# A change to a kernel

A Trainium2 kernel in raw Bass. Each change is traced through the code before it is run; then its result is given, and at the end why.

## The inputs

From the reference program:

~~~python
D_MODEL = 1024
BATCH = 1
SEQ = 256
DEPTH = 2
HEAD_DIM = 64
ATTN_SCALE = HEAD_DIM ** -0.5
SWA_HEADS = D_MODEL // 128
SWA_KV_HEADS = SWA_HEADS // 4
SWA_GROUP = SWA_HEADS // SWA_KV_HEADS
SWA_WINDOW = 128
SWA_BLOCK = 128
SC_WIDTH = D_MODEL // 2
SC_KSIZE = 3
MOBA_HEADS = D_MODEL // 128
MOBA_BLOCK = 256
MOBA_TOPK = 3
MOBA_QCHUNK = 32
N_ALIBI_HEADS = SWA_HEADS + MOBA_HEADS
FFN_HIDDEN = -(-8 * D_MODEL // (3 * 256)) * 256
ALPHA = (2 * DEPTH) ** 0.25
BETA = (8 * DEPTH) ** -0.25
LN_EPS = 1e-5
A_Q = SWA_HEADS * HEAD_DIM
A_KV = SWA_KV_HEADS * HEAD_DIM
C_QKV = MOBA_HEADS * HEAD_DIM
PROJ_SIZES = (A_Q, A_KV, A_KV,
              SC_WIDTH, SC_WIDTH, SC_WIDTH,
              C_QKV, C_QKV, C_QKV,
              D_MODEL, D_MODEL, D_MODEL)
PROJ_SPLITS = tuple(int(s) for s in np.cumsum(PROJ_SIZES)[:-1])
PROJ_WIDTH = int(sum(PROJ_SIZES))
GRID_W = 64
CTX_LEN = 256
N_MIXERS = 2
N_A_LAYERS = (DEPTH + 1) // 2
N_B_LAYERS = DEPTH // 2
CHUNK = 64
def setup_inputs(seed=0):
    out = dict(first_inputs(seed))
    for name, value in second_inputs(seed + 1).items():
        if name != "x":
            out[name + "_2"] = value
    return out
def setup_inputs(seed=0):
    import zlib
    import numpy as np
    out = dict(_drawn_inputs(seed))
    spreads = {}
    factors = {'attn_sinks': 8.0,
     'norm_mix_g_2': 5.526,
     'norm_ffn_g_2': 5.124,
     'final_norm_g_2': 2.714,
     'mlstm_conv_b_2': 8.0,
     'mlstm_igate_b_2': 8.0,
     'mlstm_head_norm_g_2': 8.0,
     'ret_group_norm_g_2': 8.0}
    for name, (base, spread) in spreads.items():
        noise = np.random.default_rng([zlib.crc32(name.encode()), seed]).standard_normal(out[name].shape)
        drawn = base * np.exp(spread * noise) if base else spread * noise
        out[name] = jnp.asarray(drawn.astype(out[name].dtype))
    for name, factor in factors.items():
        out[name] = (out[name] * factor).astype(out[name].dtype)
    return out
~~~

## The kernel

This version passes the check below. Parts that the changes do not touch are left out, as marked.

~~~python
import concourse.bass as bass
from concourse import mybir
from contextlib import ExitStack
F32 = mybir.dt.float32
U32 = mybir.dt.uint32
ALU = mybir.AluOpType
ACT = mybir.ActivationFunctionType
X_AXIS = mybir.AxisListType.X
P = 128
D = 1024
KT = D // P
SEQ = 256
# ... lines 13 to 17 left out
HEADS = 8
HD = 64
SCALE = HD ** -0.5
SLOPES = [2.0 ** (-8.0 * (i + 1.0) / 16) for i in range(16)]
HALF = 512
# ... lines 23 to 35 left out
class BankPlan:
    REL, EV, TICK, HOLD = "rel", "ev", "tick", "hold"
# ... lines 38 to 76 left out
    def full(self, stage, key, i=0):
        _, v, per, _, _ = self.units[stage, key]
        return i * per + v
# ... lines 80 to 92 left out
def view(ap, *dims):
    names = "abcd"[:len(dims)]
    return ap.rearrange(f"p ({' '.join(names)}) -> p {' '.join(names)}", **dict(zip(names[1:], dims[1:])))
def spread(ap, n):
    return ap.unsqueeze(2).to_broadcast([ap.shape[0], ap.shape[1], n])
# ... lines 98 to 105 left out
    banks = (("A", (5, 6)), ("B", (3, 7)), ("C", (1, 2)), ("D", (4,)))
    return [banks[i] for i in (2, 0, 1, 3)] if q in RUNS else banks
STREAMS = 2
CTX, LAT = 0, 1
DV = D // HEADS
CONV_TAPS = 5
GROUPS = EXPERTS // 4
SPLIT = D // 4
def fwd_col(jt, it):
    return (0, 512, 896, 1152)[jt] + P * (it - jt)
def bwd_col(jt, it):
    return {(0, 0): 0, (0, 2): 128, (0, 3): 256, (1, 0): 384, (1, 1): 512, (1, 2): 640, (1, 3): 768,
            (2, 2): 896, (3, 2): 1024, (3, 3): 1152}[jt, it]
SEEN = [[(0,), (0, 1), (0, 1, 2), (0, 1, 2, 3)], [(0, 1), (1,), (0, 1, 2, 3), (0, 1, 3)]]
COL = [fwd_col, bwd_col]
BEFORE0 = [("o", 0, 0), ("o", 0, 1)]
BESIDE0 = {0: [("o", 0, 2), ("o", 0, 3)], 1: [("v", 1, 0)], 2: [("v", 1, 1)], 3: [("v", 1, 2)], 4: [("v", 1, 3)],
           5: [("o", 1, 0)], 6: [("o", 1, 1)], 7: [("o", 1, 2)]}
BEHIND0 = [("o", 1, 3)]
BESIDE1 = {0: [("kv", 6)], 1: [("kv", 7)], 2: [("g", 0, 2)], 4: [("g", 0, 3)], 6: [("g", 1, 2)],
           8: [("g", 1, 3)]}
def streams_of(layer):
    return (CTX, LAT) if layer == 0 else (LAT,)
def streams_back(layer, g):
    return (LAT, CTX) if layer == 0 and g == GROUPS - 1 else streams_of(layer)
def out_steps(tiles):
    R, last, steps = BankPlan.REL, tiles[-1], []
    for t in tiles:
        if t != tiles[0]:
            steps += [("rT", t - 1, 0), ("rT", t - 1, 1)]
        steps += [("wo", 0, t)] + [R] * (t == last) + [("wo", 1, t)] + [R] * (t == last)
    return steps + [("rT", last, 0), ("rT", last, 1), ("lgT",)]
def half_panel(kind, i):
    steps = []
    for name, _ in unit_banks(i):
        steps += [(kind, i, name)] + [BankPlan.TICK] * (name == "A")
    return steps + [BankPlan.REL] * (i % 2)
def unit_banks(i):
    banks = (("A", (5, 6)), ("B", (3, 7)), ("C", (1, 2)), ("D", (4,)))
    return [banks[n] for n in (2, 0, 1, 3)] if i == 0 else banks
def plan_second(banks):
    R = BankPlan.REL
    hT = [("hT", s, m) for s in (CTX, LAT) for m in range(4)]
    mix0 = list(hT)
    for i in range(4):
# ... lines 151 to 163 stand in the diff
    for m in (2, 3):
        banks.release[banks.stage_panels["mix0"][0] + m] = (banks.full("mix0", ("h", HEADS - 1, 3)), 0, 0)
    plan_moe(banks, 0)
    mix1 = [("hT", LAT, m) for m in range(4)]
    for n in range(2):
        mix1 += [("q", n, 0), ("q", n, 1), R] + [("hT", CTX, m) for m in range(4) if n == 0]
    for i in range(6):
        mix1 += half_panel("kv", i)
    for h in range(HEADS + 1):
        if h < HEADS:
            mix1 += [("s", h, 0), ("s", h, 1)]
        for key in BESIDE1.get(h, ()):
            mix1 += half_panel("kv", key[1]) if key[0] == "kv" else [key] + [R] * (key[2] == 3)
        if h:
            mix1 += [("o", h - 1)]
    mix1 += [("yT", m) for m in range(4)]
    mix1 += out_steps((2, 3))
    banks.plan("mix1", mix1)
    banks.release[banks.stage_panels["mix1"][0] + 4] = (banks.full("mix1", ("o", HEADS - 1)), 0, 0)
# ... lines 183 to 192 left out
    return (kind, e) in ((("y", 0),) if layer == 0 else (("g", 1), ("u", 1)))
def quads(layer, e):
    return (layer, e) == (1, 0)
def plan_moe(banks, layer):
    R, EV = BankPlan.REL, BankPlan.EV
# ... lines 198 to 203 left out
    for kind, e in expert_steps(layer):
        if kind == "t":
            turned = [("t", e)]
        elif kind in "guy":
# ... lines 208 to 221 left out
def second_block(nc, ctx, banks, I, K, out, S):
# ... lines 223 to 226 left out
    ring, arena, ht, x, c, lnp, const, st = (S[n] for n in ("ring", "arena", "ht", "x", "c", "lnp", "const", "st"))
# ... lines 228 to 230 left out
    psum, pe_done, panel_in = S["psum"], S["pe_done"], S["panel_in"]
# ... lines 232 to 242 left out
    qk = view(arena[:, 0:4096], KT, 2 * SEQ)
    va = view(arena[:, 4096:8224], 4, HEADS, DV + 1)
    og = view(arena[:, 8224:12320], 4, D)
# ... lines 246 to 251 left out
    m_diag = view(arena[:, 12832:13856], 2, HALF)
    yt = view(arena[:, 13856:14880], 2, 4, DV)
# ... lines 254 to 256 left out
    wbuf = [[ring[:, m, 0:1280], ring[:, m, 1280:2560]] for m in (2, 3)]
    o_late = view(S["spare"][:, :], 4, HALF)
    wg32, wg = view(arena[:, 15936:16192], KT, 32), view(lnp[:, 1, :], KT, P)
    m_neg = [view(lnp[:, 1, :], 2, HALF), view(arena[:, 14880:15904], 2, HALF)]
    head_rows = nc.dram_tensor("head_rows", (64, HALF), F32, kind="Internal").ap()
    aT = view(ring[:, 2, 2560:2816], 4, 64)
    em = view(arena[:, 16160:16320], 4, 40)
    head_ss, r2 = view(st[:, 32:64], 4, HEADS), st[:, 64:72]
# ... lines 265 to 331 left out
    Q = {n: sem(n) for n in names}
    gb_in = sem("gb_in")
    mods_rows = S["mods_rows"]
    rows_saved, rows_in = sem("rows_saved"), [sem(f"rows_in_{b}") for b in range(2)]
# ... lines 336 to 339 left out
    def sync(sp, load_panel):
# ... lines 341 to 347 left out
        def experts(layer):
# ... lines 349 to 361 left out
            for kind, e in rest[:3] + [("u", 1) if layer else ("y", 0)] + rest[3:]:
                rows = rows_of(kind, e)
                if besides(layer, kind, e):
                    sp.wait_ge(pe_done, banks.full(f"mix{layer}", ("lgT",)))
# ... lines 366 to 374 left out
                if (layer, kind, e) == (1, "y", 0):
                    sp.wait_ge(pe_done, banks.full("mix1", ("yT", 3)))
# ... lines 377 to 409 left out
    def gpsimd(pool):
# ... lines 411 to 420 left out
        pool.dma_start(lnp[:, 0, :], I["mlstm_head_norm_g_2"].to_broadcast([P, D])).then_inc(Q["gain_loaded"], 16)
# ... lines 422 to 425 left out
        for h in range(HEADS):
            if h == 1:
                pool.wait_ge(pe_done, banks.full("mix0", ("aT",)))
            elif h:
                pool.wait_ge(Q["exp_w_ready"], h - 1)
            pool.dma_start(m_neg[h % 2], by_head[:, :, h, :].to_broadcast([P, 2, HALF])).then_inc(rows_in[h % 2], 16)
        pool.wait_ge(pe_done, banks.full("mix0", ("o", 1, 3)))
        for s in (CTX, LAT):
            pool.dma_start(gb[:, s, :], mods_rows[0, 1 - s:2 - s, 0:D].to_broadcast([P, D])).then_inc(gb_in, 16)
        pool.wait_ge(Q["gain_free"], 1)
        pool.dma_start(lnp[:, 0, :], I["ret_group_norm_g_2"].to_broadcast([P, D])).then_inc(Q["gain_loaded"], 16)
        pool.dma_start(logg, I["ret_decay_logit_2"].rearrange("a b h -> a (b h)").to_broadcast([P, 16])
                       ).then_inc(Q["decay_loaded"], 16)
        pool.wait_ge(pe_done, banks.full("mix1", ("hT", CTX, 3)))
        pool.dma_start(arena[:, 12288:14848], K["ret"]).then_inc(Q["ret_loaded"], 16)
        pool.dma_start(arena[:, 14848:15360], K["rope"]).then_inc(Q["ret_loaded"], 16)
        pool.wait_ge(pe_done, banks.full("mix1", ("g", 1, 3)))
        pool.dma_start(gb[:, LAT, :], mods_rows[1, 0:1, 0:D].to_broadcast([P, D])).then_inc(gb_in, 16)
        pool.wait_ge(pe_done, banks.full("exp1", ("g", 1)))
        pool.dma_start(c[:, 0, :], I["final_norm_g_2"].rearrange("(a d) -> a d", a=1).to_broadcast([P, D])
                       ).then_inc(Q["gain_loaded"], 16)
    def tensor(pe):
        mm, panel, state, transposes = nc.tensor.matmul, S["panel"], S["state"], S["transposes"]
        open_bank, wait_emptied = S["open_bank"], S["wait_emptied"]
# ... lines 450 to 501 left out
        bank = open_bank(pe, "mix0", ("gr",))
# ... lines 503 to 506 left out
        bank = open_bank(pe, "mix0", ("rb",))
# ... lines 508 to 536 left out
        def beside(stage, keys):
            for key in keys:
                if key[0] == "kv":
                    key_value(key[1])
                    continue
                if key[2] == (2 if key[0] == "g" else 0):
                    state["beside"] = panel(0, HALF)
                project(stage, [(key[2], key)], state["beside"], hT)
        beside("mix0", BEFORE0)
        wait_emptied(pe, "mix0", ("rb",))
        bank = open_bank(pe, "mix0", ("rbb",))
        mm(bank[:, 0:64], one_col[0:EXPERTS, :].to_broadcast([EXPERTS, P]), rt_diag[:, :, :, :].rearrange("p a b c -> p (a b c)"),
           start=True, stop=True).then_inc(pe_done, 1)
        pe.wait_ge(Q["rows_ready"], 1)
        bank = open_bank(pe, "mix0", ("aT",))
        for m, rows in enumerate((gate_rows, b_rows)):
            for t in range(4):
                last = nc.tensor.transpose(bank[:, 256 * m + 64 * t:256 * m + 64 * t + 64], rows[0:64, P * t:P * t + P],
# ... lines 555 to 587 stand in the diff
            if layer == 0:
                for k in range(4 * half, 4 * half + 4):
                    transposes("mix0", ("yT", k), [og[:, t, P * k:P * k + P] for t in range(4)])
                for k in range(4 * half, 4 * half + 4):
                    wait_emptied(pe, "mix0", ("yT", k))
            else:
                for m in (2 * half, 2 * half + 1):
                    transposes("mix1", ("yT", m), [ry[:, t, P * k:P * k + P] for k in (2 * m, 2 * m + 1) for t in range(TT)])
                for m in (2 * half, 2 * half + 1):
                    wait_emptied(pe, "mix1", ("yT", m))
        def project_out(layer, lhs, tiles):
            stage, first, last_tile = f"mix{layer}", tiles[0], tiles[-1]
# ... lines 600 to 603 left out
            for n in range(2):
# ... lines 605 to 607 left out
                begun.append(bank)
# ... lines 609 to 829 left out
        for h in range(HEADS + 1):
# ... lines 831 to 842 left out
            if h:
                pe.wait_ge(Q["w_ready"], HEADS + h)
# ... lines 845 to 858 left out
    def head_out(h, i):
        return og[:, i, DV * h:DV * h + DV] if h >= 4 else yt[:, h % 2, i, :]
    def scalar(act):
        step, full_bank, wait_emptied = S["astep"], S["full_bank"], S["wait_emptied"]
        A = nc.scalar.activation
# ... lines 864 to 868 left out
        def root(tiles, count):
            act.wait_ge(Q["ms_ready"], count)
            A(rs[:, tiles], rs[:, tiles], ACT.Sqrt).then_inc(Q["rms_ready"], 1)
# ... lines 872 to 879 left out
        def tiles_in(layer, tiles):
            stage = f"mix{layer}"
            for t in tiles:
# ... lines 883 to 886 left out
                A(xh[:, t, :], tokens[t], ACT.Square, accum_out=ss[:, t:t + 1]).then_inc(Q["tile_squares"], 1)
                act.wait_ge(Q["tile_ms"], at)
                A(rs[:, t:t + 1], rs[:, t:t + 1], ACT.Sqrt).then_inc(Q["tile_rms"], 1)
# ... lines 890 to 892 left out
        def take(stage, key, dst, func=ACT.Copy, part=None, scale=1.0, i=0):
            bank, freed = full_bank(act, stage, key, i)
            bank = bank if part is None else bank[:, 0:part]
            if len(dst.shape) == 3:
                bank = view(bank, dst.shape[1], dst.shape[2])
            A(dst, bank, func, scale=scale).then_inc(freed, 1)
# ... lines 899 to 911 left out
        def gates_out(stage, src, dst):
            w = SLOTS * len(src)
            bank, freed = full_bank(act, stage, ("gbc",))
            A(dst[0:2 * w, :], bank[0:2 * w, :], ACT.Copy).then_inc(freed, 1)
# ... lines 916 to 923 left out
        for i in range(4):
            if i:
                wait_emptied(act, "mix0", ("qk", i - 1, "C"))
            bank, _ = full_bank(act, "mix0", ("qk", i, "C"))
            A(qk_middle[0], bank[:, 0:SEQ], ACT.Copy).then_inc(Q["qk_first_ready"], 1)
# ... lines 929 to 931 left out
        def gate_out(n, t):
            dst = o_late[:, t, :] if n else og[:, t, 0:HALF]
            take("mix0", ("o", n, t), dst, ACT.Sigmoid)
        def value_out(n, t):
            take("mix0", ("v", n, t), va[:, t, 4 * n:4 * n + 4, 0:DV])
        for t in range(4):
            value_out(0, t)
        act.wait_ge(Q["abs_ready"], 1)
        step(A(t_rows[64:128, :], t_rows[64:128, :], ACT.Exp, scale=-1.0))
        A(t_rows[64:128, :], t_rows[64:128, :], ACT.Ln, bias=1.0).then_inc(Q["softplus_ready"], 1)
        for kind, n, t in BEFORE0:
            gate_out(n, t)
        bank, freed = full_bank(act, "mix0", ("aT",))
        A(aT, view(bank[:, 0:256], 4, 64), ACT.Copy)
# ... lines 946 to 994 stand in the diff
            take("mix0", ("yT", k), qk[:, k, :])
        def moe(layer):
            src = streams_of(layer)
            tiles = (0, 1, 2, 3) if layer == 0 else (2, 3)
            stage = f"moe{layer}"
            tiles_in(layer, tiles)
            rows = 32 * len(tiles)
            bank, freed = full_bank(act, f"mix{layer}", ("lgT",))
            A(logit_T[0:rows, :], bank[0:rows, 0:P], ACT.Copy).then_inc(freed, 1)
            act.wait_ge(Q["shift_ready"], layer + 1)
            lv = logit[:, 16 * tiles[0]:64]
            A(lv, lv, ACT.Exp).then_inc(Q["aff_exp_ready"], 1)
            tile_rows(layer, tiles[-1], 4 * layer + len(tiles))
            gates_out(stage, src, gb_moe)
            def gathered(stage, key):
                for m, s in enumerate(src):
                    bank, freed = full_bank(act, stage, key + (s, 0))
                    for k in range(4):
                        ins = A((x_last if layer else x_four)[:, k, :, SLOTS * m:SLOTS * m + SLOTS], view(bank[:, P * k:P * k + P], 4, SLOTS),
                                ACT.Identity, scale=coef[:, 2 * layer + 1, s, k:k + 1],
                                bias=shift_of(2 * layer + 1, s, k))
# ... lines 1016 to 1019 left out
            for kind, e in expert_steps(layer):
                if kind == "t":
                    bank, freed = full_bank(act, stage, ("t", e))
                    A(hidT[:, e % 2, 0:8 * w], bank[:, 0:8 * w], ACT.Copy).then_inc(freed, 1)
# ... lines 1024 to 1058 left out
        def first_product(i):
# ... lines 1060 to 1062 left out
            A(kv_middle(i)[0], bank[:, 0:SEQ], ACT.Copy).then_inc(Q["kv_first_ready"], 1)
        act.wait_ge(Q["logg_abs_ready"], 1)
        step(A(logg_t, logg_t, ACT.Exp, scale=-1.0))
        A(logg_t, logg_t, ACT.Ln, bias=1.0).then_inc(Q["logg_sp_ready"], 1)
# ... lines 1067 to 1075 left out
        act.wait_ge(pe_done, banks.full("mix1", ("kv", 5, "D")))
        def ret_gate(n, t):
            take("mix1", ("g", n, t), rg[:, t - 2, HALF * n:HALF * n + HALF], ACT.Silu)
        for h in range(HEADS + 1):
            if h < HEADS:
                if h >= 2:
                    act.wait_ge(pe_done, banks.full("mix1", ("o", h - 2)))
# ... lines 1083 to 1086 left out
            if h == HEADS:
                act.wait_ge(Q["head_ms_ready"], 3)
                A(var_th[:, :, 0:6], var_th[:, :, 0:6], ACT.Sqrt).then_inc(Q["head_rms_ready"], 1)
# ... lines 1090 to 1094 left out
            if h:
                bank, freed = full_bank(act, "mix1", ("o", h - 1))
                A(ry[:, :, DV * (h - 1):DV * h], view(bank[:, 0:SEQ], TT, DV), ACT.Copy).then_inc(freed, 1)
        act.wait_ge(Q["head_ms_ready"], 4)
        A(var_th[:, :, 6:8], var_th[:, :, 6:8], ACT.Sqrt).then_inc(Q["head_rms_ready"], 1)
# ... lines 1100 to 1109 left out
        A(x[:, 0, :], x[:, 0, :], ACT.Copy, scale=rs[:, 2:3]).then_inc(Q["first_row_ready"], 1)
    sq_dump = sb("sq_dump", [P, DV])
# ... lines 1112 to 1118 left out
    def vector(dve):
        V = nc.vector
        step, full_bank, wait_emptied = S["vstep"], S["full_bank"], S["wait_emptied"]
        TS, STT, TTo = V.tensor_scalar, V.scalar_tensor_tensor, V.tensor_tensor
        count = {"diag": 0, "tiles": 0}
        def spot(m):
            return st[:, 240 + m:241 + m]
        def mark(name, m):
            step(V.memset(spot(m), 0.0))
            V.memset(spot(m), 0.0).then_inc(Q[name], 1)
        def mean_squares(tiles, count):
            dve.wait_ge(Q["squares_ready"], count)
            TS(rs[:, tiles], ss[:, tiles], 1.0 / D, RMS_EPS, ALU.mult, ALU.add).then_inc(Q["ms_ready"], 1)
        def inverse(tiles, count):
            dve.wait_ge(Q["rms_ready"], count)
            V.reciprocal(rs[:, tiles], rs[:, tiles]).then_inc(Q["inv_ready"], 1)
# ... lines 1135 to 1142 left out
        def last_row(dst):
            TS(dst[:, 3, :], tokens[3], rs[:, 3:4], None, ALU.mult).then_inc(Q["xh_ready"], 1)
# ... lines 1145 to 1153 left out
        def diagonals(stage, layer, part, src):
            buf = gate_diag_of(stage)
            for m, (s, n) in enumerate((s, n) for s in src for n in range(2)):
                col = mods[layer][:, 8 * part + 4 * n:8 * part + 4 * n + 4, 1 - s]
                TTo(buf[:, m % buf.shape[1]], ident.unsqueeze(1).to_broadcast([P, 4, P]), spread(col, P), ALU.mult
                    ).then_inc(Q["diag_ready"], 1)
        def tiles_out(layer, src, tiles, gates):
# ... lines 1161 to 1163 left out
            for t in tiles:
# ... lines 1165 to 1178 left out
                TS(rs[:, t:t + 1], ss[:, t:t + 1], 1.0 / D, RMS_EPS, ALU.mult, ALU.add).then_inc(Q["tile_ms"], 1)
                dve.wait_ge(Q["tile_rms"], at)
                V.reciprocal(rs[:, t:t + 1], rs[:, t:t + 1]).then_inc(Q["tile_inv"], 1)
# ... lines 1182 to 1202 left out
        V.memset(spot(8), 0.0).then_inc(Q["gbias_clear"], 1)
# ... lines 1204 to 1245 left out
        def second_sums():
            dve.wait_ge(pe_done, banks.full("mix0", ("qk", 1, "A")) + 1)
# ... lines 1248 to 1254 left out
        def query_key_parts(i):
# ... lines 1256 to 1268 left out
            wait_emptied(dve, "mix0", ("qk", i, "A"))
            TTo(to[0][1], sum_16, part[3], ALU.add).then_inc(freed["B"], 1)
            TTo(to[1][0], sum_167, part[4], ALU.subtract).then_inc(freed["D"], 1)
        for m in range(0, 8, 2):
# ... lines 1273 to 1276 left out
            for name in "ABCD":
                wait_emptied(dve, "mix0", ("qk", m // 2, name))
# ... lines 1279 to 1296 left out
        bank, freed = full_bank(dve, "mix0", ("gr",))
        TS(gate_rows, bank, gate_bias, None, ALU.add).then_inc(freed, 1)
        wait_emptied(dve, "mix0", ("gr",))
        bank, freed = full_bank(dve, "mix0", ("rb",))
# ... lines 1301 to 1304 left out
        STT(out=t_rows[64:128, :], in0=gate_rows[64:128, :], scalar=-1.0, in1=gate_rows[64:128, :], op0=ALU.mult,
# ... lines 1306 to 1308 left out
        step(STT(out=lf_rows[0:64, :], in0=gate_rows[64:128, :], scalar=0.0, in1=t_rows[64:128, :], op0=ALU.min,
# ... lines 1310 to 1319 left out
        step(STT(out=b_rows[0:64, :], in0=b_rows[0:64, :], scalar=-1.0, in1=lf_rows[0:64, :], op0=ALU.mult,
                 op1=ALU.subtract))
        step(TS(lf_rows[0:64, :], lf_rows[0:64, :], -1.0, None, ALU.mult))
        V.memset(spot(9), 0.0).then_inc(Q["rows_ready"], 1)
        wait_emptied(dve, "mix0", ("aT",))
        bank, freed = full_bank(dve, "mix0", ("rbb",))
        V.tensor_copy(rt_bias[:, :, :, :].rearrange("p a b c -> p (a b c)"), bank[:, 0:64]).then_inc(freed, 1)
        masks = (later_key, earlier_key)
        def late_gain(t):
            wait_emptied(dve, "mix0", ("o", 1, t))
            step(TTo(o_late[:, t, :], o_late[:, t, :], lnp[:, 0, HALF:D], ALU.mult))
        def scale_heads(a, b, n):
            dve.wait_ge(Q["head_rms_ready"], n)
# ... lines 1333 to 1407 stand in the diff
        dve.wait_ge(Q["head_ss_ready"], HEADS)
        TS(head_ss[:, :, 6:8], head_ss[:, :, 6:8], 1.0 / DV, RMS_EPS, ALU.mult, ALU.add).then_inc(Q["head_ms_ready"], 1)
        scale_heads(6, 8, 2)
        step(TTo(og[:, :, a:D], og[:, :, a:D], o_late[:, :, b:HALF], ALU.mult))
        V.memset(spot(4), 0.0).then_inc(Q["og_ready"], 1)
        for k in (5, 7):
            bank, freed = full_bank(dve, "mix0", ("yT", k))
            V.tensor_copy(qk[:, k, :], bank).then_inc(freed, 1)
        diagonals("moe0", 0, 5, (CTX, LAT))
        tiles_out(0, (CTX, LAT), (0, 1, 2, 3), gb)
        def moe(layer):
# ... lines 1419 to 1427 left out
            for s in src:
                rows = view(logit, 4, EXPERTS)[:, 2 * s:2 * s + 2, :]
                ins = TTo(rows, rows, rt_bias[:, layer, s, :].unsqueeze(1).to_broadcast([P, 2, EXPERTS]), ALU.add)
# ... lines 1431 to 1495 left out
            def ways_back():
# ... lines 1497 to 1501 left out
                V.memset(spot(0), 0.0).then_inc(Q["back_ready"], 1)
# ... lines 1503 to 1554 left out
            V.memset(spot(1), 0.0).then_inc(Q["gain_free"], 1)
# ... lines 1556 to 1560 left out
        def key_value_sums(n):
            n_panel = banks.stage_panels["mix1"][0] + 2 + n
            dve.wait_ge(panel_in[n_panel % RING], 32 * (n_panel // RING + 1))
            if n:
                dve.wait_ge(pe_done, banks.full("mix1", ("kv", 2 * n - 1, "A")) + 1)
# ... lines 1566 to 1602 left out
        STT(out=logg_t, in0=logg, scalar=-1.0, in1=logg, op0=ALU.mult, op1=ALU.max).then_inc(Q["logg_abs_ready"], 1)
# ... lines 1604 to 1618 left out
        STT(out=logg, in0=logg, scalar=0.0, in1=logg_t, op0=ALU.min, op1=ALU.subtract).then_inc(Q["logg_ready"], 1)
# ... lines 1620 to 1644 left out
        def group_scale(a, b, n):
            dve.wait_ge(Q["head_rms_ready"], n)
# ... lines 1647 to 1649 left out
        def group_gain(n):
            if n == 0:
                dve.wait_ge(Q["gain_loaded"], 32)
# ... lines 1653 to 1658 left out
        def group_gate(n):
            half = slice(HALF * n, HALF * n + HALF)
            TTo(ry[:, :, half], ry[:, :, half], rg[:, :, half], ALU.mult).then_inc(Q["og_ready"], 1)
        for h in range(HEADS):
            if h in (3, 5, 7):
                group_stats(h - 3)
            if h == 7:
                TS(var_th[:, :, 0:6], var_th[:, :, 0:6], 1.0 / DV, RMS_EPS, ALU.mult, ALU.add).then_inc(Q["head_ms_ready"], 1)
# ... lines 1667 to 1675 left out
            V.memset(spot(6), 0.0).then_inc(Q["w_ready"], 1)
# ... lines 1677 to 1683 left out
        TS(var_th[:, :, 6:8], var_th[:, :, 6:8], 1.0 / DV, RMS_EPS, ALU.mult, ALU.add).then_inc(Q["head_ms_ready"], 1)
# ... lines 1685 to 1687 left out
        bank, freed = full_bank(dve, "mix1", ("yT", 3))
# ... lines 1689 to 1692 left out
        dve.wait_ge(Q["gain_loaded"], 48)
# ... lines 1694 to 1698 left out
        STT(out=x[:, 1, :], in0=x[:, 1, :], scalar=rs[:, 3:4], in1=c[:, 0, :], op0=ALU.mult,
            op1=ALU.mult).then_inc(Q["final_ready"], 1)
    return {"sync": sync, "gpsimd": gpsimd, "tensor": tensor, "scalar": scalar, "vector": vector}
def program(nc, I, K, out):
    banks = BankPlan()
    R, EV = BankPlan.REL, BankPlan.EV
# ... lines 1705 to 1740 left out
    with ctx:
# ... lines 1742 to 1745 left out
        ring = sb("ring", [P, RING, PANEL])
# ... lines 1747 to 1750 left out
        lnp = sb("lnp", [P, 2, D])
# ... lines 1752 to 1763 left out
        st = sb("st", [P, 256])
# ... lines 1765 to 1843 left out
        pe_done = sem("pe_done")
# ... lines 1845 to 1868 left out
        S = dict(locals())
# ... lines 1870 to 1881 left out
        def open_bank(pe, stage, key, i=0):
            b = banks.bank(stage, key)
            pe.wait_ge(bank_free[b], banks.free(stage, key, i))
            return psum[:, b, :]
        def full_bank(eng, stage, key, i=0):
            eng.wait_ge(pe_done, banks.full(stage, key, i))
            b = banks.bank(stage, key)
            return psum[:, b, :], bank_free[b]
        def wait_emptied(eng, stage, key, i=0):
            eng.wait_ge(bank_free[banks.bank(stage, key)], banks.emptied(stage, key, i))
        S.update(open_bank=open_bank, full_bank=full_bank, wait_emptied=wait_emptied)
# ... lines 1893 to 1895 left out
        def layer_panels(l):
# ... lines 1897 to 1905 left out
            va = I["w_branch_a"][l].rearrange("(g r d) n -> g d r n", g=2, r=4)
# ... lines 1907 to 1977 left out
        def _(pool):
            for dst, at, src in par_parts[4:]:
                pool.dma_start(dst[at:at + src.shape[0], :], src).then_inc(par_rest_loaded, 16)
            for l in range(DEPTH):
                if l:
                    pool.wait_ge(sinks_used, l)
                pool.dma_start(sinks, I["attn_sinks"][l:l + 1, :].to_broadcast([P, HEADS])).then_inc(sinks_loaded, 16)
# ... lines 1985 to 1988 left out
                pool.wait_ge(pe_done, banks.full("layer", ("sv", FIRST["ff"] - 1, "D"), l))
                for m, w in enumerate(("ln1_g", "ln1_b")):
                    pool.dma_start(lnp[:, m, :], I[w][l:l + 1, :].to_broadcast([P, D])).then_inc(ln1_loaded, 16)
# ... lines 1992 to 2008 left out
                for m, w in enumerate(("ln2_g", "ln2_b")):
                    pool.dma_start(lnp[:, m, :], I[w][l:l + 1, :].to_broadcast([P, D])).then_inc(ln2_loaded, 16)
                pool.wait_ge(pe_done, banks.full("layer", ("sv", SEVENS - 1, "D"), l))
# ... lines 2012 to 2268 left out
        def _(act):
# ... lines 2270 to 2275 left out
            for l in range(DEPTH):
                def take(key, dst, func=ACT.Copy, part=None):
                    bank, freed = full_bank(act, "layer", key, l)
                    bank = bank if part is None else bank[:, 0:part]
                    if len(dst.shape) == 3:
                        bank = view(bank, dst.shape[1], dst.shape[2])
                    A(dst, bank, func).then_inc(freed, 1)
# ... lines 2283 to 2289 left out
                def first_product(q):
# ... lines 2291 to 2293 left out
                    A(middle(q)[0], view(bank[:, 0:SEQ], 2, P), ACT.Copy).then_inc(first_ready, 1)
# ... lines 2295 to 2327 left out
                A(sink_e[:, 0:1], sink_e[:, 0:1], ACT.Copy).then_inc(exp_ready["a"], 1)
# ... lines 2329 to 2344 left out
                def root(n, t):
                    act.wait_ge(var_ready, 4 * l + 2 * n + t + 1)
                    A(rstd[:, t:t + 1], rstd[:, t:t + 1], ACT.Sqrt).then_inc(std_ready, 1)
# ... lines 2348 to 2366 left out
                A(st[:, 4:6], st[:, 4:6], ACT.Sqrt).then_inc(ctx_rms_ready, 1)
# ... lines 2368 to 2378 left out
        def _(dve):
# ... lines 2380 to 2382 left out
            TS, STT, TTo = V.tensor_scalar, V.scalar_tensor_tensor, V.tensor_tensor
            for b in range(BANKS):
                V.memset(st[:, b:b + 1], 0.0).then_inc(bank_free[b], 1)
# ... lines 2386 to 2389 left out
            for m in range(TT):
                dve.wait_ge(x_loaded[m], 16)
                V.memset(st[:, 240 + m:241 + m], 0.0).then_inc(x_ready, 1)
            dve.wait_ge(const_loaded, 16)
            for l in range(DEPTH):
                def weight_sums(q):
# ... lines 2396 to 2399 left out
                    if q == FIRST["ga"]:
                        dve.wait_ge(pe_done, banks.full("layer", ("pta", 7), l))
                    elif q not in (0, FIRST["ff"]):
                        dve.wait_ge(pe_done, banks.full("layer", ("sv", q - 1, "A"), l) + 1)
# ... lines 2404 to 2461 left out
                def ada_sums(i, k0, k1):
# ... lines 2463 to 2478 left out
                    if k1 == KT:
                        dve.wait_ge(ada_step, l * (12 * KT) + (2 * KT * (i + 1)))
                        V.memset(st[:, 254:255], 0.0).then_inc(ada_ready, 1)
# ... lines 2482 to 2493 left out
                V.memset(st[:, 253:254], 0.0).then_inc(c_cols_ready, 1)
# ... lines 2495 to 2808 left out
def kernel(**inputs):
# ... lines 2810 to 2813 left out
    arrays, I, K = {}, {}, {}
    for name in INPUTS:
        a = _np.ascontiguousarray(inputs[name])
        arrays[f"in_{name}"] = a
        I[name] = nc.dram_tensor(f"in_{name}", a.shape, mybir.dt.from_np(a.dtype), kind="ExternalInput").ap()
# ... lines 2819 to 2825 left out
~~~

## The check

Each version is built for the chip and then run in the instruction-level simulator with its race detector on. The run must end, and the outputs must be finite and agree with the reference within bounds. A version can fail by a data race, a semaphore race, a deadlock, NaN or inf, wrong values, a read of memory that it has not written, or a refusal by the build. The simulator fills memory that was never written with NaN and refuses most reads of bytes that still belong to an earlier tile. The race detector takes semaphore waits and drains, with what follows from them, as order. Queue order serves between TensorE's matmuls and transposes, except in the row-tile case below; on another engine it does not order a compute instruction's write after an earlier compute instruction's read, whatever the distance. It also counts as data races, when nothing orders them, two engines on one PSUM bank and 32-partition quadrant, reads included; two matmuls from different row tiles of one tiling mode into one bank and quadrant; and two Pool instructions in which different Q7 cores both read or both write the same 16 partitions, the cores being counted from each operand's start partition. A wait on an engine's compute instruction covers its earlier compute instructions. Most reads of SBUF or PSUM bytes last written under another tensor's name are refused, padding included.

## Change 1, to the kernel above

~~~diff
--- before.py
+++ after.py
@@ -151,13 +151,12 @@
         mix0 += half_panel("qk", i)
     mix0 += [("gr",), ("rb",)]
     mix0 += [("v", 0, t) for t in range(4)] + [R] + BEFORE0 + [("rbb",), ("aT",)]
-    for h in range(HEADS + 1):
-        if h < HEADS:
-            mix0 += [("s", h, 0), ("s", h, 1), ("s", h, 2)]
+    for h in range(HEADS):
+        if h % 2 == 0:
+            mix0 += [("s", h + n, j) for j in range(3) for n in range(2)]
         for key in BESIDE0.get(h, ()):
             mix0 += [key] + [R] * (key[2] == 3)
-        if h:
-            mix0 += [("h", h - 1, i) for i in range(4)]
+        mix0 += [("h", h, i) for i in range(4)]
     mix0 += BEHIND0 + [R] + [("yT", k) for k in range(KT)]
     mix0 += out_steps(range(4))
     banks.plan("mix0", mix0)
@@ -555,33 +554,37 @@
                                            ident[0:64, 0:64])
         last.then_inc(pe_done, 1)
         pe.wait_ge(Q["silu_ready"], 8)
-        for h in range(HEADS + 1):
-            if h in (1, 5):
+        def score_pair(h):
+            q = [qk[64 * n:64 * n + 64, h // 2, :] for n in range(2)]
+            k = [qk[64 * n:64 * n + 64, 4 + h // 2, :] for n in range(2)]
+            for j in range(2):
+                both = [open_bank(pe, "mix0", ("s", h + n, j)) for n in range(2)]
+                for n in range(2):
+                    mm(both[n], k[n][:, P * j:P * j + P], q[n], start=True, stop=True).then_inc(pe_done, 1)
+            both = [open_bank(pe, "mix0", ("s", h + n, 2)) for n in range(2)]
+            for j in range(2):
+                for n in range(2):
+                    last = mm(both[n][:, SEQ * j:SEQ * j + SEQ], k[n][:, SEQ + P * j:SEQ + P * j + P], q[n][:, SEQ:2 * SEQ],
+                              start=True, stop=True)
+                    if j:
+                        last.then_inc(pe_done, 1)
+        for h in range(HEADS):
+            if h % 2 == 0:
+                score_pair(h)
+            beside("mix0", BESIDE0.get(h, ()))
+            if h % 4 == 0:
                 for t in range(4):
                     wait_emptied(pe, "mix0", ("v", h // 4, t))
-            if h < HEADS:
-                q = qk[64 * (h % 2):64 * (h % 2) + 64, h // 2, :]
-                k = qk[64 * (h % 2):64 * (h % 2) + 64, 4 + h // 2, :]
-                for j in range(2):
-                    bank = open_bank(pe, "mix0", ("s", h, j))
-                    mm(bank, k[:, P * j:P * j + P], q, start=True, stop=True).then_inc(pe_done, 1)
-                bank = open_bank(pe, "mix0", ("s", h, 2))
-                for j in range(2):
-                    last = mm(bank[:, SEQ * j:SEQ * j + SEQ], k[:, SEQ + P * j:SEQ + P * j + P], q[:, SEQ:2 * SEQ],
-                              start=True, stop=True)
+            w = wbuf[h % 2]
+            pe.wait_ge(Q["w_ready"], h + 1)
+            for i in range(4):
+                bank = open_bank(pe, "mix0", ("h", h, i))
+                for d in range(2):
+                    for j in SEEN[d][i]:
+                        a = COL[d](j, i)
+                        last = mm(bank[:, (DV + 1) * d:(DV + 1) * (d + 1)], w[d][:, a:a + P], va[:, j, h, :],
+                                  start=j == SEEN[d][i][0], stop=j == SEEN[d][i][-1])
                 last.then_inc(pe_done, 1)
-            beside("mix0", BESIDE0.get(h, ()))
-            if h:
-                w = wbuf[(h - 1) % 2]
-                pe.wait_ge(Q["w_ready"], h)
-                for i in range(4):
-                    bank = open_bank(pe, "mix0", ("h", h - 1, i))
-                    for d in range(2):
-                        for j in SEEN[d][i]:
-                            a = COL[d](j, i)
-                            last = mm(bank[:, (DV + 1) * d:(DV + 1) * (d + 1)], w[d][:, a:a + P], va[:, j, h - 1, :],
-                                      start=j == SEEN[d][i][0], stop=j == SEEN[d][i][-1])
-                    last.then_inc(pe_done, 1)
         beside("mix0", BEHIND0)
         def turn_heads(layer, half):
             pe.wait_ge(Q["og_ready"], 2 * layer + half + 1)
@@ -946,49 +949,60 @@
         step(A(em, view(bank[:, 256:512], 4, 64)[:, :, 0:40], ACT.Exp))
         A(st[:, 248:249], em[:, 0, 0:1], ACT.Copy).then_inc(freed, 1)
         wait_emptied(act, "mix0", ("aT",))
-        for h in range(HEADS + 1):
-            if h < HEADS:
-                w = wbuf[h % 2]
-                act.wait_ge(rows_in[h % 2], 16 * (h // 2 + 1))
-                if h >= 2:
-                    act.wait_ge(pe_done, banks.full("mix0", ("h", h - 2, 3)))
-                for d in range(2):
-                    act.wait_ge(Q["mdiag_ready"], 2 * h + d + 1)
-                    for j in range(4):
-                        bias = aT[:, j, 32 * d + h:32 * d + h + 1]
-                        a = COL[d](j, j)
-                        A(w[d][:, a:a + P], m_diag[:, d, P * j:P * j + P], ACT.Exp, bias=bias)
-                        if d == 0 and j < 3:
-                            A(w[d][:, a + P:a + P * (4 - j)], m_neg[h % 2][:, d, P * (j + 1):HALF], ACT.Exp, bias=bias)
-                        elif d == 1 and j == 0:
-                            A(w[d][:, P:3 * P], m_neg[h % 2][:, d, SEQ:HALF], ACT.Exp, bias=bias)
-                        elif d == 1 and j == 1:
-                            A(w[d][:, a - P:a], m_neg[h % 2][:, d, 0:P], ACT.Exp, bias=bias)
-                            A(w[d][:, a + P:a + 3 * P], m_neg[h % 2][:, d, SEQ:HALF], ACT.Exp, bias=bias)
-                        elif d == 1 and j == 3:
-                            A(w[d][:, a - P:a], m_neg[h % 2][:, d, SEQ:SEQ + P], ACT.Exp, bias=bias)
-                A(st[:, 249:250], em[:, 0, 0:1], ACT.Copy).then_inc(Q["exp_w_ready"], 1)
+        def decays(h):
+            w = wbuf[h % 2]
+            act.wait_ge(rows_in[h % 2], 16 * (h // 2 + 1))
+            if h >= 2:
+                act.wait_ge(pe_done, banks.full("mix0", ("h", h - 2, 3)))
+            for d in range(2):
+                act.wait_ge(Q["mdiag_ready"], 2 * h + d + 1)
+                for j in range(4):
+                    bias = aT[:, j, 32 * d + h:32 * d + h + 1]
+                    a = COL[d](j, j)
+                    A(w[d][:, a:a + P], m_diag[:, d, P * j:P * j + P], ACT.Exp, bias=bias)
+                    if d == 0 and j < 3:
+                        A(w[d][:, a + P:a + P * (4 - j)], m_neg[h % 2][:, d, P * (j + 1):HALF], ACT.Exp, bias=bias)
+                    elif d == 1 and j == 0:
+                        A(w[d][:, P:3 * P], m_neg[h % 2][:, d, SEQ:HALF], ACT.Exp, bias=bias)
+                    elif d == 1 and j == 1:
+                        A(w[d][:, a - P:a], m_neg[h % 2][:, d, 0:P], ACT.Exp, bias=bias)
+                        A(w[d][:, a + P:a + 3 * P], m_neg[h % 2][:, d, SEQ:HALF], ACT.Exp, bias=bias)
+                    elif d == 1 and j == 3:
+                        A(w[d][:, a - P:a], m_neg[h % 2][:, d, SEQ:SEQ + P], ACT.Exp, bias=bias)
+            A(st[:, 249:250], em[:, 0, 0:1], ACT.Copy).then_inc(Q["exp_w_ready"], 1)
+        def beside_out(h):
             for kind, n, t in BESIDE0.get(h, ()):
                 if kind == "v":
                     value_out(n, t)
                 else:
                     gate_out(n, t)
-            if h == HEADS:
-                act.wait_ge(Q["head_ms_ready"], 1)
-                A(head_ss[:, :, 0:6], head_ss[:, :, 0:6], ACT.Sqrt).then_inc(Q["head_rms_ready"], 1)
-            if h == HEADS:
-                for kind, n, t in BEHIND0:
-                    gate_out(n, t)
-                for k in range(4):
-                    take("mix0", ("yT", k), qk[:, k, :])
+        def head_squares(h):
+            act.wait_ge(Q["yt_ready"], h + 1)
+            for i in range(4):
+                ins = A(sq_dump[:, :], head_out(h, i), ACT.Square, accum_out=head_ss[:, i, h:h + 1])
+                if i < 3:
+                    step(ins)
+            ins.then_inc(Q["head_ss_ready"], 1)
+            act.wait_ge(Q["head_ss_ready"], h + 1)
+        decays(0)
+        for h in range(0, HEADS, 2):
+            decays(h + 1)
+            beside_out(h)
             if h:
-                act.wait_ge(Q["yt_ready"], h)
-                for i in range(4):
-                    ins = A(sq_dump[:, :], head_out(h - 1, i), ACT.Square, accum_out=head_ss[:, i, h - 1:h])
-                    if i < 3:
-                        step(ins)
-                ins.then_inc(Q["head_ss_ready"], 1)
-                act.wait_ge(Q["head_ss_ready"], h)
+                head_squares(h - 1)
+            if h + 2 < HEADS:
+                decays(h + 2)
+                beside_out(h + 1)
+                head_squares(h)
+        beside_out(HEADS - 1)
+        head_squares(HEADS - 2)
+        act.wait_ge(Q["head_ms_ready"], 1)
+        A(head_ss[:, :, 0:6], head_ss[:, :, 0:6], ACT.Sqrt).then_inc(Q["head_rms_ready"], 1)
+        for kind, n, t in BEHIND0:
+            gate_out(n, t)
+        for k in range(4):
+            take("mix0", ("yT", k), qk[:, k, :])
+        head_squares(HEADS - 1)
         act.wait_ge(Q["head_ms_ready"], 2)
         A(head_ss[:, :, 6:8], head_ss[:, :, 6:8], ACT.Sqrt).then_inc(Q["head_rms_ready"], 1)
         for k in (4, 6):
@@ -1333,75 +1347,86 @@
             step(V.reciprocal(head_ss[:, :, a:b], head_ss[:, :, a:b]))
             o = og[:, :, DV * a:DV * b].rearrange("p t (h d) -> p t h d", h=b - a)
             step(TTo(o, o, head_ss[:, :, a:b].unsqueeze(3).to_broadcast([P, 4, b - a, DV]), ALU.mult))
-        for h in range(HEADS + 1):
-            if h < HEADS:
-                if h:
-                    dve.wait_ge(Q["exp_w_ready"], h)
-                dve.wait_ge(rows_in[h % 2], 16 * (h // 2 + 1))
-                for d in range(2):
-                    TTo(view(m_diag[:, d, :], 4, P), view(m_neg[h % 2][:, d, :], 4, P),
-                        masks[d].unsqueeze(1).to_broadcast([P, 4, P]), ALU.add).then_inc(Q["mdiag_ready"], 1)
-                dve.wait_ge(Q["exp_w_ready"], h + 1)
-                w = wbuf[h % 2]
-                def weigh(d, a, bank, col, n):
-                    return STT(out=w[d][:, a:a + n], in0=bank[:, col:col + n], scalar=SCALE, in1=w[d][:, a:a + n],
-                               op0=ALU.mult, op1=ALU.mult)
-                bank, freed = full_bank(dve, "mix0", ("s", h, 0))
-                weigh(0, 0, bank, 0, HALF)
-                weigh(1, 0, bank, 0, P)
-                weigh(1, P, bank, SEQ, SEQ).then_inc(freed, 1)
-                bank, freed = full_bank(dve, "mix0", ("s", h, 1))
-                weigh(0, 512, bank, P, 3 * P)
-                weigh(1, 384, bank, 0, HALF).then_inc(freed, 1)
-                bank, freed = full_bank(dve, "mix0", ("s", h, 2))
-                weigh(0, 896, bank, 0, SEQ)
-                weigh(0, 1152, bank, SEQ + P, P)
-                weigh(1, 896, bank, 0, P)
-                weigh(1, 1024, bank, SEQ, SEQ).then_inc(freed, 1)
-                wait_emptied(dve, "mix0", ("s", h, 2))
-                V.memset(spot(6), 0.0).then_inc(Q["w_ready"], 1)
-            if h == HEADS:
-                scale_heads(0, 6, 1)
-                V.memset(spot(4), 0.0).then_inc(Q["og_ready"], 1)
+        def masked(h):
             if h:
-                if h >= 3:
-                    dve.wait_ge(Q["head_ss_ready"], h - 2)
-                both = []
-                for i in range(4):
-                    bank, freed = full_bank(dve, "mix0", ("h", h - 1, i))
-                    both.append((view(bank[:, 0:2 * (DV + 1)], 2, DV + 1), freed))
-                    ins = STT(out=r2[:, 2 * i:2 * i + 2], in0=both[i][0][:, :, DV], scalar=-1.0,
-                              in1=em[:, i, h - 1:h + 32:32], op0=ALU.mult, op1=ALU.max)
+                dve.wait_ge(Q["exp_w_ready"], h)
+            dve.wait_ge(rows_in[h % 2], 16 * (h // 2 + 1))
+            for d in range(2):
+                TTo(view(m_diag[:, d, :], 4, P), view(m_neg[h % 2][:, d, :], 4, P),
+                    masks[d].unsqueeze(1).to_broadcast([P, 4, P]), ALU.add).then_inc(Q["mdiag_ready"], 1)
+        def weigh_head(h):
+            dve.wait_ge(Q["exp_w_ready"], h + 1)
+            w = wbuf[h % 2]
+            def weigh(d, a, bank, col, n):
+                return STT(out=w[d][:, a:a + n], in0=bank[:, col:col + n], scalar=SCALE, in1=w[d][:, a:a + n],
+                           op0=ALU.mult, op1=ALU.mult)
+            bank, freed = full_bank(dve, "mix0", ("s", h, 0))
+            weigh(0, 0, bank, 0, HALF)
+            weigh(1, 0, bank, 0, P)
+            weigh(1, P, bank, SEQ, SEQ).then_inc(freed, 1)
+            bank, freed = full_bank(dve, "mix0", ("s", h, 1))
+            weigh(0, 512, bank, P, 3 * P)
+            weigh(1, 384, bank, 0, HALF).then_inc(freed, 1)
+            bank, freed = full_bank(dve, "mix0", ("s", h, 2))
+            weigh(0, 896, bank, 0, SEQ)
+            weigh(0, 1152, bank, SEQ + P, P)
+            weigh(1, 896, bank, 0, P)
+            weigh(1, 1024, bank, SEQ, SEQ).then_inc(freed, 1)
+            wait_emptied(dve, "mix0", ("s", h, 2))
+            V.memset(spot(6), 0.0).then_inc(Q["w_ready"], 1)
+        def head_values(h):
+            if h >= 2:
+                dve.wait_ge(Q["head_ss_ready"], h - 1)
+            both = []
+            for i in range(4):
+                bank, freed = full_bank(dve, "mix0", ("h", h, i))
+                both.append((view(bank[:, 0:2 * (DV + 1)], 2, DV + 1), freed))
+                ins = STT(out=r2[:, 2 * i:2 * i + 2], in0=both[i][0][:, :, DV], scalar=-1.0,
+                          in1=em[:, i, h:h + 33:32], op0=ALU.mult, op1=ALU.max)
+            step(ins)
+            for i in range(4):
+                ins = TTo(r2[:, 2 * i:2 * i + 2], r2[:, 2 * i:2 * i + 2], both[i][0][:, :, DV], ALU.max)
+            step(ins)
+            step(V.reciprocal(r2, r2))
+            for i in range(4):
+                ins = TS(head_out(h, i), both[i][0][:, 0, 0:DV], r2[:, 2 * i:2 * i + 1], None, ALU.mult)
+            step(ins)
+            for i in range(4):
+                STT(out=head_out(h, i), in0=both[i][0][:, 1, 0:DV], scalar=r2[:, 2 * i + 1:2 * i + 2],
+                    in1=head_out(h, i), op0=ALU.mult, op1=ALU.add).then_inc(both[i][1], 1)
+            for i in range(4):
+                wait_emptied(dve, "mix0", ("h", h, i))
+            V.memset(spot(5), 0.0).then_inc(Q["yt_ready"], 1)
+            if h == 0:
+                for t in range(4):
+                    wait_emptied(dve, "mix0", ("o", 0, t))
+                dve.wait_ge(Q["gain_loaded"], 16)
+                for t in range(4):
+                    ins = TTo(og[:, t, 0:HALF], og[:, t, 0:HALF], lnp[:, 0, 0:HALF], ALU.mult)
                 step(ins)
-                for i in range(4):
-                    ins = TTo(r2[:, 2 * i:2 * i + 2], r2[:, 2 * i:2 * i + 2], both[i][0][:, :, DV], ALU.max)
-                step(ins)
-                step(V.reciprocal(r2, r2))
-                for i in range(4):
-                    ins = TS(head_out(h - 1, i), both[i][0][:, 0, 0:DV], r2[:, 2 * i:2 * i + 1], None, ALU.mult)
-                step(ins)
-                for i in range(4):
-                    STT(out=head_out(h - 1, i), in0=both[i][0][:, 1, 0:DV], scalar=r2[:, 2 * i + 1:2 * i + 2],
-                        in1=head_out(h - 1, i), op0=ALU.mult, op1=ALU.add).then_inc(both[i][1], 1)
-                for i in range(4):
-                    wait_emptied(dve, "mix0", ("h", h - 1, i))
-                V.memset(spot(5), 0.0).then_inc(Q["yt_ready"], 1)
-                if h == 1:
-                    for t in range(4):
-                        wait_emptied(dve, "mix0", ("o", 0, t))
-                    dve.wait_ge(Q["gain_loaded"], 16)
-                    for t in range(4):
-                        ins = TTo(og[:, t, 0:HALF], og[:, t, 0:HALF], lnp[:, 0, 0:HALF], ALU.mult)
-                    step(ins)
-                if h <= 4:
-                    o = og[:, :, DV * (h - 1):DV * h]
-                    step(TTo(o, o, yt[:, (h - 1) % 2], ALU.mult))
-            if h >= 6:
-                late_gain(h - 6)
-            if h == HEADS - 1:
+            if h <= 3:
+                o = og[:, :, DV * h:DV * h + DV]
+                step(TTo(o, o, yt[:, h % 2], ALU.mult))
+            if h >= 5:
+                late_gain(h - 5)
+            if h == HEADS - 2:
                 dve.wait_ge(Q["head_ss_ready"], 6)
                 TS(head_ss[:, :, 0:6], head_ss[:, :, 0:6], 1.0 / DV, RMS_EPS, ALU.mult, ALU.add
                    ).then_inc(Q["head_ms_ready"], 1)
+        masked(0)
+        masked(1)
+        for h in range(0, HEADS, 2):
+            weigh_head(h)
+            weigh_head(h + 1)
+            if h + 2 < HEADS:
+                masked(h + 2)
+            head_values(h)
+            if h + 2 < HEADS:
+                masked(h + 3)
+            else:
+                scale_heads(0, 6, 1)
+                V.memset(spot(4), 0.0).then_inc(Q["og_ready"], 1)
+            head_values(h + 1)
         late_gain(3)
         a, b = HALF + 2 * DV, 2 * DV
         step(TTo(og[:, :, HALF:a], og[:, :, HALF:a], o_late[:, :, 0:b], ALU.mult))
~~~

### Trace

1. The hunks in diff order.
- `plan_second`: per even h, six score units in order j then head, then `BESIDE0[h]`, then `("h", h, i)`. Touches bank assignment and `pe_done` numbers.
- `tensor`: `score_pair` interleaves two heads on partitions 0..63 and 64..127; value products follow in the same trip.
- `scalar`: `decays`, `beside_out`, `head_squares` reordered. Touches `wbuf` (ring slots 2 and 3), `head_ss`, `exp_w_ready`, `head_ss_ready`.
- `vector`: `masked`, `weigh_head`, `head_values` reordered. Touches `m_diag`, `w`, `r2`, `yt`, `og`, `mdiag_ready`, `w_ready`, `yt_ready`, `og_ready`.

2. Does the plan agree with the PE stream? For h=0 the plan holds s(0,0), s(1,0), s(0,1), s(1,1), s(0,2), s(1,2), then o(0,2), o(0,3), R, then h(0,0..3). `score_pair(0)` increments for j=0 n=0,1; j=1 n=0,1; and in the last group only at j=1, n=0 then 1. That is six increments in plan order. `beside` then gives two and the value loop four. Trip 1 has no scores: v(1,0), h(1,0..3). Trip 7: o(1,2), h(7,0..3), then `BEHIND0`. The numbers agree everywhere.

3. Do two row tiles meet in one bank? Head h uses rows 0..63 and head h+1 rows 64..127, each writing its own `both[n]`. The two units of a pair are open at once, so they need distinct banks; `BankPlan`'s assignment is left out. Within `both[n]` the two matmuls of s(·,2) come from one row tile, on columns 0..255 and 256..511, each with `start=True, stop=True`. The second start clears bits and not data, as the Trainium skill says of PSUM, and neither half accumulates further. The printed lines show no clash. Shared `pe_done` increments are also sound: the skill's TensorE page states that matmuls end in program order across tiles.

4. Can the new order deadlock? First trips: DVE `masked(0)`, `masked(1)` need `exp_w_ready` 1, which `decays(0)` gives. `decays(1)` needs `mdiag_ready` 3 and 4, which `masked(1)` gives. `weigh_head(0)` and `(1)` need `exp_w_ready` 1 and 2. PE h(0,·) needs `w_ready` 1. `decays(2)` waits for h(0,3) and `mdiag_ready` 5 and 6, from `masked(2)`, placed before `head_values(0)`. Pool's rows for head 2 need `exp_w_ready` 1. All of these can be met.

5. Middle trip, h=4: DVE `weigh_head(4)`, `(5)`, `masked(6)`, `head_values(4)`, `masked(7)`, `head_values(5)`. The last waits for `head_ss_ready` 4, from `head_squares(3)`, which ACT runs after `decays(5)` and `beside_out(4)`. PE gives o/v units before the h units, so `beside_out(4)` gets v(1,3), and PE's wait for v(1,3) emptied is met by the same call. `late_gain(0)` needs o(1,0) emptied, by `beside_out(5)` after `decays(6)`; `decays(6)` needs only h(4,3) and `masked(6)`. No cycle.

6. Last trip, h=6: `head_values(6)` ends with `head_ss_ready` 6, given by `head_squares(5)` after `decays(7)` and `beside_out(6)`. `beside_out(7)` and `head_squares(6)` need o(1,2) and `yt_ready` 7. Then `head_ms_ready` 1 leads to the square root, `scale_heads(0, 6, 1)`, and `og_ready`. `head_values(7)` gives `yt_ready` 8, met by `head_squares(7)`. The slice `em[:, i, h:h + 33:32]` at h=7 is 7:40:32, two elements inside 40. The tail closes.

7. Does `m_diag` stay safe? It is one buffer. `masked(h)` for h≥1 waits `exp_w_ready` h, the increment after all of `decays(h-1)`. The guard stands. `yt[:, h % 2]` is rewritten by `head_values(h)` only after `head_ss_ready` h-1, so after squares of head h-2. Closed also.

8. Who else uses the bytes of `wbuf`? `wbuf = [[ring[:, m, 0:1280], ring[:, m, 1280:2560]] for m in (2, 3)]`, so head 0 writes slot 2 and head 1 writes slot 3. In the mix0 plan, R falls after qk half 1 and half 3 (panels 0, 1), after v(0,3) (panel 2), and after o(0,3) (panel 3). `banks.release[... + m]` for m in (2, 3) holds exactly panels 2 and 3 until h(7,3), which fits their slots being `wbuf`. So the weights for o(0,0..3) lie in slot 3. They are read through `state["beside"] = panel(0, HALF)`, eight k-tiles of 512 columns, which covers columns 0..2559.

9. Is head 0's write safe? It touches slot 2, the v(0,·) panel. ACT ran `value_out(0, t)` for t=0..3 beforehand, each waiting on `pe_done` for that unit. Ordered.

10. Is head 1's write into slot 3 after the reads by o(0,2) and o(0,3)? The removed ACT loop ran head 0's exponentials, then `gate_out(0, 2)` and `gate_out(0, 3)`, whose `full_bank` waited for both units, and only then head 1's exponentials. The new code has `decays(0)`, then `decays(1)`, then `beside_out(0)`. That wait now comes after the writes.

11. Does another wait in `decays(1)` cover it? `rows_in[1]` at 16 comes from pool after `full("mix0", ("aT",))`; aT follows only o(0,0) and o(0,1). There is no `pe_done` wait since h<2. `mdiag_ready` 3 and 4 come from `masked(1)`, which waits for `exp_w_ready` 1 and `rows_in[1]`. DVE now reaches `masked(1)` before `weigh_head(0)`, and its earlier PE wait is for rbb, before o(0,2). Even the score units precede o(0,2) on PE. No chain reaches o(0,3).

12. The conflict is therefore ACT writing `w[0]`, `w[1]` of `wbuf[1]` against PE reading the o(0,2), o(0,3) weights in the same slot 3. PE may also be held in `score_pair(0)` or for banks. Values could be damaged on a slow PE schedule, but the missing order exists on any.

13. Ranking: the unordered read and write in ring slot 3 occurs early in mix0, and a detector that goes by semaphore order sees it whatever the timing. Wrong values are only possible and would show later. No deadlock or illegal operand was found. The forecast is a data race between `decays(1)` and the gate projection's last two tiles.

Verdict before the run: it fails with a data race (chance of passing: 5 in 100).

### Result

The version failed with a data race.

~~~text
RaceCondition: Single-core race (core 0)
WRITE(ring) without proper synchronization with prior op READ(ring) which is PE instruction #4064, but this WRITE is only synchronized with PE instructions through #4047.
Prior Instruction I-5859 :  PE Matmult wait:S[bank_free_1]>=58 out=[dt.float32@psum_set+512:[[4096, 128], [1, 512]]] in=[dt.float32@ring_set+12288:[[24576, 128], [1, 512]], dt.float32@ht_set+384:[[4096, 128], [1, 128]]] start_tensor_calc=True stop_tensor_calc=False tile_size=(128, 128) tile_position=(0, 0) 
Current Instruction I-10315 : ACT Activation wait:S[mdiag_ready]>=3 out=[dt.float32@ring_set+12288:[[24576, 128], [1, 128]]] in=[dt.float32@arena_set+12832:[[16384, 128], [1, 128]], dt.float32@ring_set+10753:[[24576, 128], [1, 1]], 1, 0] func=ActivationFunctionType.Exp 
~~~

## Trying a fix

Step 10 found this fault: ACT I-10315, in `decays(1)`, writes ring_set+12288, which PE I-5859, the tile 3 matmul of o(0,3), reads without an ordering wait. `beside_out(0)` must precede `decays(1)`, since its `full_bank` waits supply that order and drain both banks.

~~~diff
--- before.py
+++ after.py
@@ -986,8 +986,9 @@
             act.wait_ge(Q["head_ss_ready"], h + 1)
         decays(0)
+        beside_out(0)
         for h in range(0, HEADS, 2):
             decays(h + 1)
-            beside_out(h)
             if h:
+                beside_out(h)
                 head_squares(h - 1)
             if h + 2 < HEADS:
~~~

`gate_out(0, 3)` waits for the last slot 3 read before `decays(1)` writes. The new risk is a deadlock: head 1's three score banks stay full until `decays(1)`, so o(0,2) and o(0,3) need other banks. Those of head 0 can be emptied after `decays(0)`, and rotation over eight banks likely leaves rbb's and aT's. The left-out bank plan and a second fault behind the paired row tiles remain as doubts, but a pass is likelier. Chance of passing: 82 in 100.

The patched version passed the check.

The run confirms that the order closes the race and that no deadlock or second fault follows in the simulator; the patched version was not run on a chip. The patch cures the fault. It gives up `decays(1)` ahead of the two gate copies. "`beside_out(0)` must precede `decays(1)`" is too strong: in `decays`, a wait at h == 1 for `banks.full("mix0", ("o", 0, 3))` would order the write too, though whether PE could then open the bank of o(0,3) before o(0,2) is copied out rests on left-out lines. The bank rotation was a guess at left-out lines.

## Why change 1 failed

The deciding rule is that semaphore waits or drains, with what follows from them, must order the write after the earlier read; it comes from the check. The Trainium skill's overview calls unsynced concurrent access to the same memory a real hazard. Before the change, the `full_bank` waits inside `gate_out` stood ahead of head 1's exponentials and protected slot 3. A chip could overwrite gate weights if PE ran late; no version was run on a chip.

The trace in hindsight. The forecast was right. Steps 10 and 11 decided it, by finding the two `gate_out` waits behind head 1's writes and no other chain that covers them. Step 4 has one false detail: `masked(0)` does not wait for `exp_w_ready`, since that wait stands under `if h:`. If it did, `decays(0)`, which needs `mdiag_ready` 1 and 2 from `masked(0)`, could never finish. Only `masked(1)` waits for 1, so the finding of no deadlock in the first trips is unaffected. Step 5 says that `decays(6)` needs only h(4,3) and `masked(6)`; it also waits for `rows_in[0]`, which `masked(6)` has waited for already, so no cycle follows. Step 8 inferred from the release lines that the weights of `("o", 0, 3)` lie in slot 3, since the ring code is left out; both operands at offset 12288 settle that. Step 3 left open the banks of a score pair, because the bank assignment is not printed. The patched version keeps `score_pair` and the plan, and its pass settles that doubt in the simulator only.

To carry over. When work on an engine is reordered and a buffer doubles as a landing slot for weights, find for each write that moves earlier the wait that covered the slot's last reader, and check whether it, or another chain of waits, still puts the write after that reader.
